# Hand-over from the output projection to the first MLP layer: weight sums of the first pair, order of the activation pieces, and placement of the last residual transposes

A Trainium2 kernel in Tile, reviewed for correctness before it was run.

## The reference

~~~python
import math
import jax, jax.numpy as jnp
from jax import lax
import numpy as np
D_MODEL = 2048
BATCH = 1
SEQ = 512
DEPTH = 1
CHUNK = 64
N_MIXERS = 4
CONV_KERNEL = 31
LN_EPS = 1e-5
RWKV_HEAD_DIM = 64
RWKV_HEADS = D_MODEL // RWKV_HEAD_DIM
DECAY_LORA = 96
AAA_LORA = 96
GATE_LORA = 256
GN_EPS = 64e-5
SHORT_KERNEL = 3
FOX_HEAD_DIM = 128
FOX_HEADS = D_MODEL // FOX_HEAD_DIM
Q_BLOCK = 128
D_FF = 4 * D_MODEL
RMS_EPS = 1e-6
kernel_name = "hybrid_conformer_rwkv7_shortconv_fox_trunk"
def _n_layers_of(m):
    return (DEPTH - m + N_MIXERS - 1) // N_MIXERS
def rmsnorm(x, g):
    xf = x.astype(jnp.float32)
    y = xf * lax.rsqrt(jnp.mean(xf * xf, axis=-1, keepdims=True) + RMS_EPS)
    return (y * g.astype(jnp.float32)).astype(x.dtype)
def layernorm(x, g, b):
    xf = x.astype(jnp.float32)
    mu = jnp.mean(xf, axis=-1, keepdims=True)
    var = jnp.mean(jnp.square(xf - mu), axis=-1, keepdims=True)
    y = (xf - mu) * lax.rsqrt(var + LN_EPS)
    return (y * g.astype(jnp.float32) + b.astype(jnp.float32)).astype(x.dtype)
def causal_dwconv(x, w):
    K = w.shape[0]
    return lax.conv_general_dilated(
        x, w[:, None, :].astype(x.dtype), window_strides=(1,), padding=[(K - 1, 0)],
        dimension_numbers=('NWC', 'WIO', 'NWC'), feature_group_count=x.shape[-1])
def conformer_conv(h, w_in, b_in, dw, dw_b, ln_g, ln_b, w_out, b_out):
    u = h @ w_in + b_in
    val, gate = jnp.split(u, 2, axis=-1)
    u = val * jax.nn.sigmoid(gate)
    u = causal_dwconv(u, dw) + dw_b
    u = jax.nn.silu(layernorm(u, ln_g, ln_b))
    return u @ w_out + b_out
def rwkv7_time_mix(h, mu, w_rkv, w0, w1, w2, a0, a1, a2, g1, g2, k_k, k_a, r_k, gn_g, gn_b, w_o):
    B, T, D = h.shape
    H, N = RWKV_HEADS, RWKV_HEAD_DIM
    f32 = jnp.float32
    xx = jnp.pad(h, ((0, 0), (1, 0), (0, 0)))[:, :T] - h
    xr, xw, xk, xv, xa, xg = (h + xx * mu[i] for i in range(6))
    r = xr @ w_rkv[0]
    k = xk @ w_rkv[1]
    v = xv @ w_rkv[2]
    w = -jax.nn.softplus(-(w0 + jnp.tanh(xw @ w1) @ w2).astype(f32)) - 0.5
    a = jax.nn.sigmoid(a0 + (xa @ a1) @ a2)
    g = jax.nn.sigmoid(xg @ g1) @ g2
    kk = (k * k_k).astype(f32).reshape(B, T, H, N)
    kk = kk / jnp.maximum(jnp.sqrt(jnp.sum(kk * kk, axis=-1, keepdims=True)), 1e-12)
    k = k * (1 + (a - 1) * k_a)
    def heads(t):
        return t.astype(f32).reshape(B, T, H, N)
    r_h, k_h, v_h, a_h = heads(r), heads(k), heads(v), heads(a)
    decay = jnp.exp(-jnp.exp(w)).reshape(B, T, H, N)
    def to_chunks(t):
        return t.transpose(1, 0, 2, 3).reshape(T // CHUNK, CHUNK, B, H, N)
    xs = tuple(to_chunks(t) for t in (r_h, decay, k_h, v_h, -kk, kk * a_h))
    def frame_step(S, inp):
        r_t, w_t, k_t, v_t, a_t, b_t = inp
        sa = jnp.einsum('bhij,bhj->bhi', S, a_t)
        S = S * w_t[:, :, None, :] + sa[..., None] * b_t[:, :, None, :] + v_t[..., None] * k_t[:, :, None, :]
        y = jnp.einsum('bhij,bhj->bhi', S, r_t)
        return S, y
    def chunk_step(S, chunk):
        return lax.scan(frame_step, S, chunk)
    S0 = jnp.zeros((B, H, N, N), f32)
    _, y = lax.scan(chunk_step, S0, xs)
    y = y.reshape(T, B, H, N).transpose(1, 0, 2, 3)
    mean = jnp.mean(y, axis=-1, keepdims=True)
    var = jnp.mean(jnp.square(y - mean), axis=-1, keepdims=True)
    y = ((y - mean) * lax.rsqrt(var + GN_EPS)).reshape(B, T, D) * gn_g.astype(f32) + gn_b.astype(f32)
    bonus = (jnp.sum(r_h * k_h * r_k.astype(f32), axis=-1, keepdims=True) * v_h).reshape(B, T, D)
    y = (y + bonus).astype(h.dtype)
    return (y * g) @ w_o
def short_conv(h, w_in, conv_w, w_out):
    u = h @ w_in
    gate_b, gate_c, hv = jnp.split(u, 3, axis=-1)
    z = causal_dwconv(gate_c * hv, conv_w)
    return (gate_b * z) @ w_out
def fox_attention(h, w_qkvf, b_f, w_o):
    B, T, D = h.shape
    H, Dh = FOX_HEADS, FOX_HEAD_DIM
    f32 = jnp.float32
    u = h @ w_qkvf
    def heads(t):
        return t.reshape(B, T, H, Dh).transpose(0, 2, 1, 3)
    q, k, v = heads(u[..., :D]), heads(u[..., D:2 * D]), heads(u[..., 2 * D:3 * D])
    log_f = jax.nn.log_sigmoid((u[..., 3 * D:] + b_f).astype(f32))
    c = jnp.cumsum(log_f, axis=1).transpose(0, 2, 1)
    scale = 1.0 / math.sqrt(Dh)
    outs = []
    for blk in range(T // Q_BLOCK):
        q0 = blk * Q_BLOCK
        q1 = q0 + Q_BLOCK
        s = jnp.einsum('bhqd,bhkd->bhqk', q[:, :, q0:q1], k[:, :, :q1]).astype(f32) * scale
        s = s + c[:, :, q0:q1, None] - c[:, :, None, :q1]
        mask = (q0 + jnp.arange(Q_BLOCK))[:, None] >= jnp.arange(q1)[None, :]
        s = jnp.where(mask, s, -jnp.inf)
        p = jax.nn.softmax(s, axis=-1).astype(v.dtype)
        outs.append(jnp.einsum('bhqk,bhkd->bhqd', p, v[:, :, :q1]))
    o = jnp.concatenate(outs, axis=2).transpose(0, 2, 1, 3).reshape(B, T, D)
    return o @ w_o
def sq_relu_mlp(h, w1, w2):
    return jnp.square(jax.nn.relu(h @ w1)) @ w2
def setup_inputs(seed: int = 0) -> dict:
    key = jax.random.key(seed)
    ks = iter(jax.random.split(key, 48))
    D = D_MODEL
    nA, nB, nC, nD = (_n_layers_of(m) for m in range(N_MIXERS))
    H, N = RWKV_HEADS, RWKV_HEAD_DIM
    def nrm(shape, scale):
        return jax.random.normal(next(ks), shape, jnp.float32) * scale
    def gain(shape):
        return 1.0 + nrm(shape, 0.02)
    inp = {}
    inp["x"] = nrm((BATCH, SEQ, D), 1.0)
    inp["norm1_g"] = gain((DEPTH, D))
    inp["norm2_g"] = gain((DEPTH, D))
    inp["mlp_w1"] = nrm((DEPTH, D, D_FF), D ** -0.5)
    inp["mlp_w2"] = nrm((DEPTH, D_FF, D), D_FF ** -0.5)
    inp["cc_w_in"] = nrm((nA, D, 2 * D), D ** -0.5)
    inp["cc_b_in"] = nrm((nA, 2 * D), 0.02)
    inp["cc_dw"] = nrm((nA, CONV_KERNEL, D), CONV_KERNEL ** -0.5)
    inp["cc_dw_b"] = nrm((nA, D), 0.02)
    inp["cc_ln_g"] = gain((nA, D))
    inp["cc_ln_b"] = nrm((nA, D), 0.02)
    inp["cc_w_out"] = nrm((nA, D, D), D ** -0.5)
    inp["cc_b_out"] = nrm((nA, D), 0.02)
    inp["rw_mu"] = jax.random.uniform(next(ks), (nB, 6, D), jnp.float32)
    inp["rw_w_rkv"] = nrm((nB, 3, D, D), D ** -0.5)
    inp["rw_w0"] = jax.random.uniform(next(ks), (nB, D), jnp.float32, -6.0, -1.0)
    inp["rw_w1"] = nrm((nB, D, DECAY_LORA), D ** -0.5)
    inp["rw_w2"] = nrm((nB, DECAY_LORA, D), 0.5 * DECAY_LORA ** -0.5)
    inp["rw_a0"] = nrm((nB, D), 0.02)
    inp["rw_a1"] = nrm((nB, D, AAA_LORA), D ** -0.5)
    inp["rw_a2"] = nrm((nB, AAA_LORA, D), AAA_LORA ** -0.5)
    inp["rw_g1"] = nrm((nB, D, GATE_LORA), D ** -0.5)
    inp["rw_g2"] = nrm((nB, GATE_LORA, D), GATE_LORA ** -0.5)
    inp["rw_k_k"] = 0.85 + nrm((nB, D), 0.1)
    inp["rw_k_a"] = 1.0 + nrm((nB, D), 0.1)
    inp["rw_r_k"] = nrm((nB, H, N), 0.1)
    inp["rw_gn_g"] = gain((nB, D))
    inp["rw_gn_b"] = nrm((nB, D), 0.02)
    inp["rw_w_o"] = nrm((nB, D, D), D ** -0.5)
    inp["sc_w_in"] = nrm((nC, D, 3 * D), D ** -0.5)
    inp["sc_conv_w"] = nrm((nC, SHORT_KERNEL, D), SHORT_KERNEL ** -0.5)
    inp["sc_w_out"] = nrm((nC, D, D), D ** -0.5)
    w_qkv = nrm((nD, D, 3 * D), D ** -0.5)
    w_f = nrm((nD, D, FOX_HEADS), 0.1 * D ** -0.5)
    inp["fx_w_qkvf"] = jnp.concatenate([w_qkv, w_f], axis=-1)
    inp["fx_b_f"] = jax.random.uniform(next(ks), (nD, FOX_HEADS), jnp.float32, 1.0, 5.0)
    inp["fx_w_o"] = nrm((nD, D, D), D ** -0.5)
    inp["final_g"] = gain((D,))
    return inp
def reference(x, norm1_g, norm2_g, mlp_w1, mlp_w2,
              cc_w_in, cc_b_in, cc_dw, cc_dw_b, cc_ln_g, cc_ln_b, cc_w_out, cc_b_out,
              rw_mu, rw_w_rkv, rw_w0, rw_w1, rw_w2, rw_a0, rw_a1, rw_a2, rw_g1, rw_g2,
              rw_k_k, rw_k_a, rw_r_k, rw_gn_g, rw_gn_b, rw_w_o,
              sc_w_in, sc_conv_w, sc_w_out,
              fx_w_qkvf, fx_b_f, fx_w_o, final_g):
    for i in range(DEPTH):
        m, j = i % N_MIXERS, i // N_MIXERS
        h = rmsnorm(x, norm1_g[i])
        if m == 0:
            y = conformer_conv(h, cc_w_in[j], cc_b_in[j], cc_dw[j], cc_dw_b[j],
                               cc_ln_g[j], cc_ln_b[j], cc_w_out[j], cc_b_out[j])
        elif m == 1:
            y = rwkv7_time_mix(h, rw_mu[j], rw_w_rkv[j], rw_w0[j], rw_w1[j], rw_w2[j],
                               rw_a0[j], rw_a1[j], rw_a2[j], rw_g1[j], rw_g2[j],
                               rw_k_k[j], rw_k_a[j], rw_r_k[j], rw_gn_g[j], rw_gn_b[j], rw_w_o[j])
        elif m == 2:
            y = short_conv(h, sc_w_in[j], sc_conv_w[j], sc_w_out[j])
        else:
            y = fox_attention(h, fx_w_qkvf[j], fx_b_f[j], fx_w_o[j])
        x = x + y
        x = x + sq_relu_mlp(rmsnorm(x, norm2_g[i]), mlp_w1[i], mlp_w2[i])
    return rmsnorm(x, final_g)
_drawn_inputs = setup_inputs
def setup_inputs(seed=0):
    import zlib
    import numpy as np
    out = dict(_drawn_inputs(seed))
    spreads = {}
    factors = {'norm1_g': 4.382,
     'norm2_g': 3.318,
     'cc_b_in': 4.415,
     'cc_ln_g': 4.163,
     'cc_ln_b': 5.001,
     'cc_b_out': 3.082,
     'final_g': 8.082,
     'cc_dw_b': 6.826}
    for name, (base, spread) in spreads.items():
        noise = np.random.default_rng([zlib.crc32(name.encode()), seed]).standard_normal(out[name].shape)
        drawn = base * np.exp(spread * noise) if base else spread * noise
        out[name] = __import__('jax').numpy.asarray(drawn.astype(out[name].dtype))
    for name, factor in factors.items():
        out[name] = (out[name] * factor).astype(out[name].dtype)
    return out
~~~

## The kernel before

This version passed the check below.

Parts that the change does not touch are left out, as marked.

~~~python
from contextlib import ExitStack
import numpy as np
import concourse.bacc as bacc
import concourse.bass as bass
import concourse.tile as tile
from concourse import mybir
from concourse._compat import with_exitstack
from concourse.bass_utils import run_bass_kernel_spmd
from concourse.masks import make_identity
F32 = mybir.dt.float32
F32R = mybir.dt.float32r
AF = mybir.ActivationFunctionType
ALU = mybir.AluOpType
PSUM = bass.MemoryType.PSUM
P = 128
T = 512
D = 2048
FF = 8192
NT = D // P
NTOK = T // P
KC = 31
LN_EPS = 1e-5
RMS_EPS = 1e-6
GROUP = 8
NG = FF // P // GROUP
POOL_TAPS = 6
FILL = 120
LAST_POOL = 8
PE_TAPS = (16, 16)
ACT_TAPS = (7, 3)
GATE_A = 15
GATE_B = 5
B_STEPS = (3, 2)
B_ACT = (1, 1)
B_PE = (3, 6)
B_SUMS = (11, 13, 14)
B_DONE = 11
B_FROM = (3, 2)
C_EMIT = (3,)
AHEAD_OUT = (7, 9, 10, 11)
FIRST_POOL = 7
STAT_AT = 13
ROW_AT = 3
SQ_AT = (10, 12, 14, 15)
SQ_DVE = ()
LO_W0 = "vvvvvvgg"
LO_A = "ggggvvgggvvvgvgg"
LO_B = "gvgvgvgvgvgvgvgv"
LO_C = "vvvg"
BLOCKS = ("11", "12", "21", "22")
LOADS = {"P1": ("11",), "P2": ("21",), "P3": (), "P4": (), "P5": ("12",), "P6": ("22",), "P7": ()}
ORDER = [("P1", 0), ("P5", 0), ("P2", 0), ("P1", 1), ("P5", 1), ("P2", 1), ("P6", 0), ("P6", 1), ("P3", 0), ("P7", 0),
         ("P7", 1), ("P3", 1), ("P4", 0), ("P4", 1)]
FIRST = ("P1", "P5", "P6", "P2", "P7", "P3", "P4")
LEFT = {"P1": 0, "P4": 1, "P2": 2, "P5": 3, "P6": 4, "P7": 5, "P3": 6}
FORE = 1024
BANK = {"P1": "X", "P6": "X", "P7": "X", "P4": "X", "P5": "Y", "P3": "Y", "P2": "Z"}
READS = {"P1": "11", "P6": "12", "P7": "22", "P4": "21", "P5": "22", "P3": "12", "P2": "11"}
OPENS = ("P1", "P5", "P2")
LO_POOL = ("P2",)
SLOTS = 7
FETCH = ((0, 2), (0, 6), (0, 10), (1, 12))
V_G1, V_G2, V_BV, V_BG, V_DWB, V_LNG, V_LNB, V_BOUT = (16 * i for i in range(8))
V_DW = 128
V_END = V_DW + KC * NT
HT = T // 2
@with_exitstack
def trunk(ctx: ExitStack, tc: tile.TileContext, xT, x2d, vec, fg, w_in, w_out, w1s, w2s, w2b, out):
    nc = tc.nc
    const = ctx.enter_context(tc.tile_pool(name="const", bufs=1))
    tmp = ctx.enter_context(tc.tile_pool(name="tmp", bufs=10))
    eps_rms = const.tile([P, 1], F32, name="eps_rms")
    root0 = const.tile([P, 1], F32, name="root0")
    shift = const.tile([P, T], F32, name="shift")
    big = ctx.enter_context(tc.tile_pool(name="big", bufs=8))
    wts = ctx.enter_context(tc.tile_pool(name="wts", bufs=4))
    left = ExitStack()
    sides = left.enter_context(tc.tile_pool(name="sides", bufs=16))
    ctx.enter_context(tc.tile_pool(name="fill", bufs=1, side="right")).tile([P, FILL], F32, name="fill")
    right = ExitStack()
    early = right.enter_context(tc.tile_pool(name="early", bufs=1, side="right"))
    gone = ExitStack()
    fore = gone.enter_context(tc.tile_pool(name="fore", bufs=1, side="right"))
    dram = ctx.enter_context(tc.tile_pool(name="dram", bufs=1, space=bass.MemoryType.DRAM))
    psm = ctx.enter_context(tc.tile_pool(name="psm", bufs=6, space=PSUM))
    psx = ctx.enter_context(tc.tile_pool(name="psx", bufs=2, space=PSUM))
    def bank(tag="mm"):
        return (psm if tag == "mm" else psx).tile([P, 512], F32, tag=tag, name=tag)
    def engine(letter):
        return nc.vector if letter == "v" else nc.gpsimd
    class Plain:
        def __init__(self, src, eng):
            self.src, self.eng = src, eng
        def load(self):
            pass
        def sum(self):
            pass
        def make(self, hi, lo, cut=None):
            raw = wts.tile([P, 1024], F32, tag="raw", name="raw", bufs=4)
            if self.eng is None:
                nc.sync.dma_start(out=raw, in_=self.src)
                nc.scalar.copy(out=hi, in_=raw)
                for sl in (slice(0, 512), slice(512, 1024)):
                    st = bank("ax")
                    nc.scalar.copy(out=st, in_=hi[:, sl].bitcast(F32))
                    nc.vector.tensor_tensor(out=lo[:, sl], in0=raw[:, sl], in1=st, op=ALU.subtract)
                return
            for sl in (slice(0, cut), slice(cut, 1024)) if cut else (slice(0, 1024),):
                nc.sync.dma_start(out=raw[:, sl], in_=self.src[:, sl])
                nc.scalar.copy(out=hi[:, sl], in_=raw[:, sl])
                (nc.vector if sl.stop == cut else self.eng).tensor_tensor(out=lo[:, sl], in0=raw[:, sl], in1=hi[:, sl].bitcast(F32), op=ALU.subtract)
    class Lead(Plain):
        raw = None
        def load(self):
            if self.raw is None:
                self.raw = wts.tile([P, 1024], F32, tag="raw", name="raw", bufs=4)
                nc.sync.dma_start(out=self.raw, in_=self.src)
        def make(self, hi, lo):
            nc.scalar.copy(out=hi, in_=self.raw)
            self.eng.tensor_tensor(out=lo, in0=self.raw, in1=hi.bitcast(F32), op=ALU.subtract)
    class Sums:
        def __init__(self, src):
            self.src = src
            self.raw = {}
        def buffer(self, b):
            pool, tag, n = (wts, "raw", 4) if b in ("22", "5") else (big, "rb", 8)
            return pool.tile([P, 1024], F32, tag=tag, name=f"b{b}", bufs=n)
        def get(self, b, hs):
            if (b, hs) not in self.raw:
                self.raw[b, hs] = t = self.buffer(b)
                nc.sync.dma_start(out=t, in_=self.src[BLOCKS.index(b), hs])
            return self.raw[b, hs]
    class Factor:
        def __init__(self, sums, product, hs):
            self.sums, self.product, self.hs = sums, product, hs
        def load(self):
            for b in LOADS[self.product]:
                self.sums.get(b, self.hs)
        def sum(self):
            raw, hs = self.sums.raw, self.hs
            def less(to, x, y):
                nc.gpsimd.tensor_tensor(out=raw[to, hs], in0=raw[x, hs], in1=raw[y, hs], op=ALU.subtract)
                return raw[to, hs]
            if self.product == "P1":
                self.s = raw["11", hs]
            elif self.product == "P2":
                self.s = raw["21", hs]
            elif self.product == "P3":
                self.s = raw["22", hs]
            elif self.product == "P5":
                raw["5", hs] = self.sums.buffer("5")
                self.s = less("5", "12", "11")
            elif self.product == "P6":
                self.s = less("11", "22", "5")
            elif self.product == "P7":
                self.s = less("12", "22", "12")
            else:
                self.s = less("21", "21", "11")
        def make(self, hi, lo):
            nc.scalar.copy(out=hi, in_=self.s)
            if self.product in LO_POOL:
                nc.gpsimd.tensor_tensor(out=lo, in0=self.s, in1=hi.bitcast(F32), op=ALU.subtract)
                return
            for sl in (slice(0, 512), slice(512, 1024)):
                st = bank("ax")
                nc.scalar.copy(out=st, in_=hi[:, sl].bitcast(F32))
                nc.vector.tensor_tensor(out=lo[:, sl], in0=self.s[:, sl], in1=st, op=ALU.subtract)
    class Early:
        def __init__(self, src, raw, product):
            self.src, self.raw, self.product = src, raw, product
        def load(self):
            for b in {"P1": ("11", "12"), "P5": ("22",), "P6": ("21",)}.get(self.product, ()):
                if b not in self.raw:
                    pool, tag, n = (wts, "raw", 4) if b[0] == "1" else (big, "rb", 8)
                    self.raw[b] = t = pool.tile([P, 1024], F32, tag=tag, name=f"b{b}", bufs=n)
                    nc.sync.dma_start(out=t, in_=self.src[BLOCKS.index(b)])
        def sum(self):
            pass
        def make(self, hi, lo):
            raw = self.raw
            halves = (slice(0, 512), slice(512, 1024))
            def block(b):
                nc.scalar.copy(out=hi, in_=raw[b])
                nc.gpsimd.tensor_tensor(out=lo, in0=raw[b], in1=hi.bitcast(F32), op=ALU.subtract)
            def summed(x):
                for i, sl in enumerate(halves):
                    nc.scalar.copy(out=hi[:, sl], in_=work[x][i])
                    nc.vector.tensor_tensor(out=lo[:, sl], in0=work[x][i], in1=hi[:, sl].bitcast(F32), op=ALU.subtract)
            def less(to, x, y):
                for i, sl in enumerate(halves):
                    a, b = (work[z][i] if z in work else raw[z][:, sl] for z in (x, y))
                    nc.vector.tensor_tensor(out=work[to][i], in0=a, in1=b, op=ALU.subtract)
            if self.product == "P1":
                block("11")
                for i, sl in enumerate(halves):
                    nc.scalar.copy(out=work["A"][i], in_=raw["12"][:, sl])
                less("B", "A", "11")
            elif self.product == "P5":
                summed("B")
                less("A", "22", "B")
            elif self.product == "P6":
                summed("A")
            elif self.product == "P2":
                block("21")
                less("B", "A", "11")
            elif self.product == "P7":
                summed("B")
            elif self.product == "P3":
                block("22")
                less("A", "21", "A")
            else:
                summed("A")
    class Stream:
        AHEAD = 4
        LOAD = 3
        SUM = 0
        def __init__(self, items):
            self.items = items
            self.made = []
            self.summed = 0
        def emit(self, cut=None):
            i = len(self.made)
            for x in self.items[i : i + self.LOAD + 1]:
                x.load()
            while self.summed < min(i + self.SUM + 1, len(self.items)):
                self.items[self.summed].sum()
                self.summed += 1
            hi = wts.tile([P, 1024], F32R, tag="wh", name="wh")
            lo = wts.tile([P, 1024], F32R, tag="wl", name="wl")
            self.items[i].make(hi, lo, **({"cut": cut} if cut else {}))
            self.made.append((hi, lo))
        def get(self, i):
            while len(self.made) < min(i + 1 + self.AHEAD, len(self.items)):
                self.emit()
            return self.made[i]
    items = []
    for j in range(NT):
        items += [Plain(w_in[j, c], engine(LO_W0[4 * j + c]) if j < 2 else nc.gpsimd) for c in range(4)]
    for q in range(4):
        items += [Plain(w_out[q, c], None if q == 3 and c in (5, 7) else nc.gpsimd) for c in range(0 if q else 4, 8)]
    NPAIR = FF // P // 2
    LASTS = NPAIR - GROUP // 4
    for n in range(NPAIR):
        raw = {}
        items += [Early(w1s[n], raw, x) for x in FIRST]
    items += [Lead(w2b[0, n], nc.gpsimd) for n in range(4)]
    for g in range(NG):
        for q in range(2):
            sums = Sums(w2s[g, q])
            items += [Factor(sums, *x) for x in ORDER if x[1] == 0 or g < NG - 1]
    stream = Stream(items)
    cursor = [0]
    work = {}
    def chunk():
        got = stream.get(cursor[0])
        cursor[0] += 1
        return got
    v = early.tile([P, V_END], F32, name="v")
# ... lines 259 to 261 left out
    ident = early.tile([P, P], F32, name="ident")
    ones = early.tile([P, 1], F32, name="ones")
    early.tile([P, 8], F32, name="fill2")
    nc.vector.memset(ones, 1.0)
    mean1 = fore.tile([P, P], F32, name="mean1")
# ... lines 267 to 269 left out
    NU = 3
    us = [fore.tile([P, KC - 1 + T], F32, name=f"u{i}") for i in range(NU)]
    for u in us:
        nc.vector.memset(u[:, : KC - 1], 0.0)
    def inv_sqrt(var, eps_tile, eps, n):
        s = tmp.tile([P, n], F32, tag="st", name="s")
        nc.scalar.activation(out=s, in_=var, func=AF.Sqrt, bias=eps_tile, scale=1.0)
        y = tmp.tile([P, n], F32, tag="st", name="y")
        nc.vector.reciprocal(out=y, in_=s)
        ve = tmp.tile([P, n], F32, tag="st", name="ve")
        nc.vector.tensor_scalar(out=ve, in0=var, scalar1=eps, scalar2=-0.5, op0=ALU.add, op1=ALU.mult)
        yy = tmp.tile([P, n], F32, tag="st", name="yy")
        nc.vector.tensor_tensor(out=yy, in0=y, in1=y, op=ALU.mult)
        nc.vector.tensor_tensor(out=yy, in0=yy, in1=ve, op=ALU.mult)
        r = tmp.tile([P, n], F32, tag="st", name="r")
# ... lines 285 to 291 left out
    def split_scaled(src, g, name):
        hi = sides.tile([P, T], F32R, tag="hh", name=f"{name}h")
        lo = sides.tile([P, T], F32R, tag="hl", name=f"{name}l")
        nc.scalar.activation(out=hi, in_=src, func=AF.Copy, scale=g)
        nc.vector.scalar_tensor_tensor(out=lo, in0=src, scalar=g, in1=hi.bitcast(F32), op0=ALU.mult, op1=ALU.subtract)
        return hi, lo
    def mm3(ps, w, x, first, last, **how):
        (wh, wl), (xh, xl) = w, x
        nc.tensor.matmul(out=ps, lhsT=wh, rhs=xh, start=first, stop=False, **how)
        nc.tensor.matmul(out=ps, lhsT=wh, rhs=xl, start=False, stop=False, **how)
        nc.tensor.matmul(out=ps, lhsT=wl, rhs=xh, start=False, stop=last, **how)
    acc1 = early.tile([P, T], F32, name="acc1")
    acc2 = fore.tile([P, T], F32, name="acc2")
    xt = [early.tile([P, T], F32, tag="xa", bufs=16, name=f"xt{k}") for k in range(NT)]
# ... lines 306 to 319 left out
    def gate(j):
        pv, pg = pvg[j]
        tg = early.tile([P, T], F32, tag="t", name="tg", bufs=4)
        nc.vector.tensor_tensor(out=tg, in0=row1, in1=pg, op=ALU.mult)
        nc.vector.tensor_tensor(out=pv, in0=row1, in1=pv, op=ALU.mult)
        sig = early.tile([P, T], F32, tag="t", name="sig", bufs=4)
# ... lines 326 to 331 left out
    def d_tile(j):
        if j // 2 not in two:
            two[j // 2] = big.tile([P, 2 * T], F32, tag="rb", name="d")
        return two[j // 2][:, j % 2 * T :][:, :T]
    def conv(j, pool_taps, beside=None):
# ... lines 337 to 341 left out
        for k in range(pool_taps):
            a, w = tap(k)
            prod = fore.tile([P, T], F32, tag="prod", name="prod", bufs=3)
# ... lines 345 to 352 left out
            if pacc is None:
                pacc = fore.tile([P, T], F32, tag="pacc", name="pacc", bufs=2)
# ... lines 355 to 373 left out
    def sums(j):
# ... lines 375 to 382 left out
        else:
            nc.gpsimd.tensor_tensor(out=acc1, in0=acc1, in1=dj, op=ALU.add)
            sq = early.tile([P, T], F32, tag="t", name="sq", bufs=4)
# ... lines 386 to 392 left out
    with tc.manual_schedule():
        stream.AHEAD = 0
        sq_acc = bank("ax")
        ms = tmp.tile([P, NTOK], F32, tag="st", name="ms")
        def squares(b):
            t = big.tile([P, 2 * T], F32, tag="rb", name="xs")
# ... lines 399 to 405 left out
        for k in range(NT):
# ... lines 407 to 417 left out
            elif k < NT // 2:
                sq = early.tile([P, T], F32, tag="t", name="sq", bufs=4)
# ... lines 420 to 433 left out
        mq = tmp.tile([P, NTOK], F32, tag="st", name="mq")
# ... lines 435 to 442 left out
        for k in range(NT):
            if k == ROW_AT:
                row1 = fore.tile([P, T], F32, tag="row", name="row1", bufs=1)
# ... lines 446 to 454 left out
    def out_ahead(c):
        raw = wts.tile([P, 1024], F32, tag="raw", name="raw", bufs=4)
        nc.sync.dma_start(out=raw, in_=w_out[0, c])
        for i in range(2):
            r = raw[:, i * 512 : (i + 1) * 512]
            hi = early.tile([P, 512], F32R, tag="xa", bufs=16, name="oh")
            lo = early.tile([P, 512], F32R, tag="xa", bufs=16, name="ol")
# ... lines 462 to 464 left out
    diags = fore.tile([P, max(*PE_TAPS, 1), P], F32, tag="dg", name="dg", bufs=1)
# ... lines 466 to 476 left out
    H = T // 2
# ... lines 478 to 480 left out
    class Half:
        def __init__(self, s):
            self.s = s
            self.sl = slice(s * H, (s + 1) * H)
# ... lines 485 to 498 left out
        def gate(self):
            tg = early.tile([P, H], F32, tag="t", name="tg", bufs=4)
            nc.vector.tensor_tensor(out=tg, in0=row1[:, self.sl], in1=self.pg[:, :H], op=ALU.mult)
            sig = early.tile([P, H], F32, tag="t", name="sig", bufs=4)
# ... lines 503 to 507 left out
        def act_taps(self, lo, hi):
            for k in range(lo, hi):
                a, w = self.tap(k)
                prod = fore.tile([P, H], F32, tag="prod", name="prod", bufs=3)
                nc.scalar.activation(out=prod, in_=a, func=AF.Copy, scale=w)
                if k == 0:
                    self.pacc = fore.tile([P, H], F32, tag="pah", name="pah", bufs=2)
# ... lines 515 to 522 left out
        def dve_taps(self):
# ... lines 524 to 543 left out
            if self.np:
                nc.vector.tensor_tensor(out=dj, in0=dj, in1=self.pe[:, :H], op=ALU.add)
        def cols(self, base, src, first, last):
            for b in range(2):
                o = b * P + (self.s * H if src.shape[-1] == T else 0)
# ... lines 549 to 554 left out
        def square(self):
            self.sq = early.tile([P, H], F32, tag="t", name="sq", bufs=4)
            nc.scalar.activation(out=self.sq, in_=dl[:, self.sl], func=AF.Square)
        def small(self, name):
            return tmp.tile([P, 2], F32, tag="st", name=name)
        def moments(self):
            m2 = tmp.tile([P, 4], F32, tag="st", name="m2")
# ... lines 562 to 589 left out
    class Norm:
        def __init__(self, k, halves, lo_eng):
            if len(vs) == k:
                vs.append((sides.tile([P, T], F32R, tag="hh", name="vh"), sides.tile([P, T], F32R, tag="hl", name="vl")))
# ... lines 594 to 601 left out
        def scale(self):
# ... lines 603 to 605 left out
            self.v = early.tile([P, H * len(self.halves)], F32, tag="t", name="vj", bufs=4)
# ... lines 607 to 610 left out
    def pipeline(norms, after):
# ... lines 612 to 621 left out
        after(i)
    def out_mm(ps, w, k, sl, first, last):
        wh, wl = w
        hi, lo = vs[k]
# ... lines 626 to 629 left out
    with tc.manual_schedule():
        stream.AHEAD = 0
        held = [chunk() for _ in range(4)]
        A, B = Half(0), Half(1)
# ... lines 634 to 654 left out
        sq14 = early.tile([P, T], F32, tag="t", name="sq", bufs=4)
# ... lines 656 to 714 left out
        def after_b(k):
            out_mm(ps, wo[k], k, B.sl, False, k == NT - 1)
            if k < 8:
                for i in (2 * k, 2 * k + 1):
                    xr.append(early.tile([P, T], F32, tag="xa", bufs=16, name=f"xr{i}"))
                    nc.sync.dma_start(out=xr[i], in_=xT[:, i, :])
        pipeline([Norm(k, (B,), engine(LO_B[k])) for k in range(NT)], after_b)
        for _ in range(4):
            stream.emit()
    xt = xr
    gone.close()
    yr = right.enter_context(tc.tile_pool(name="yr", bufs=8, side="right", reuse_waits="tile"))
    prep = gone.enter_context(tc.tile_pool(name="prep", bufs=2, side="right", reuse_waits="tile"))
    HOME = {"P1": (sides, "hh", 16), "P5": (sides, "hh", 16), "P2": (sides, "hl", 16), "P6": (sides, "hl", 16),
            "P7": (early, "xa", 16), "P3": (early, "xa", 16), "P4": (yr, "y4", 8)}
    y = {}
    parts = {}
    acc = [[dram.tile([P, 512], F32, name=f"x2_{b}_{n}") for n in range(4)] for b in range(NTOK)]
    ss, r2 = shift[:, :20], shift[:, 20:24]
    first, second = slice(0, HT), slice(HT, T)
    sub = ALU.subtract
    def scaled(j, to):
        nc.scalar.activation(out=to, in_=xt[j], func=AF.Copy, scale=col(V_G2, j))
        parts[j] = to
    def y_sums(p, names, pool=None):
        if ("s", p) not in parts:
            t = pool.tile([P, 4 * HT], F32, tag="rb", name="ysums") if pool is big else prep.tile([P, 4 * HT], F32, tag="ysums", name="ysums", bufs=1)
            parts["s", p] = dict(zip(("s3", "s1", "s2", "s4"), (t[:, i * HT : (i + 1) * HT] for i in range(4))))
        s = parts["s", p]
        even, odd = parts[2 * p], parts.get(2 * p + 1)
        for x in names:
            if x == "s1":
                nc.vector.tensor_tensor(out=s["s1"], in0=even[:, first], in1=odd[:, first], op=ALU.add)
            elif x == "s2":
                nc.vector.tensor_tensor(out=s["s2"], in0=s["s1"], in1=even[:, second], op=sub)
            elif x == "s3":
                nc.vector.tensor_tensor(out=s["s3"], in0=even[:, second], in1=even[:, first], op=sub)
            else:
                nc.vector.tensor_tensor(out=s["s4"], in0=odd[:, second], in1=s["s2"], op=sub)
    def pieces(p, products):
        for x in products:
            pool, tag, n = (early, "t", 4) if p > 5 and x in ("P7", "P3") else HOME[x]
            t = pool.tile([P, T], F32R, tag=tag, name="y", bufs=n)
            if x in ("P1", "P2", "P4"):
                f = parts[2 * p + (x != "P1")][:, first if x == "P4" else second]
            else:
                f = parts["s", p][{"P5": "s1", "P6": "s2", "P7": "s3", "P3": "s4"}[x]]
            nc.scalar.copy(out=t[:, :HT], in_=f)
            nc.vector.tensor_tensor(out=t[:, HT:], in0=f, in1=t[:, :HT].bitcast(F32), op=sub)
            y[p, x] = t
    def residual(tiles, rows, pt, pool=early):
        n, width = tiles[0] // 4, len(tiles) * P
        for i, b in enumerate(rows):
            for j, x in enumerate(tiles):
                nc.tensor.transpose(out=pt[:, i * width + j * P :][:, :P], in_=xt[x][:, b * P : (b + 1) * P], identity=ident)
        if pool is early:
            x2, sq = (early.tile([P, 512], F32, tag="t", name=x, bufs=4) for x in ("x2", "sq"))
        else:
            t = prep.tile([P, 2 * T], F32, tag="x", name="x2")
            x2, sq = t[:, :T], t[:, T:]
        nc.scalar.copy(out=x2, in_=pt)
        for i, b in enumerate(rows):
            sl = slice(i * width, (i + 1) * width)
            nc.scalar.dma_start(out=acc[b][n][:, tiles[0] % 4 * P :][:, :width], in_=x2[:, sl])
            k = 5 * b + n + (tiles[0] % 4) // 2
            nc.scalar.activation(out=sq[:, sl], in_=pt[:, sl], func=AF.Square, accum_out=ss[:, k : k + 1])
    def evacuate(j, ps):
        nc.vector.scalar_tensor_tensor(out=xt[j], in0=ps, scalar=col(V_BOUT, j), in1=xt[j], op0=ALU.add, op1=ALU.add)
    def beside(q, c):
        j = 4 * q - 4
        if c == 2:
            for i in range(4):
                scaled(j + i, xt[j + i])
            y_sums(j // 2, ("s3", "s1", "s2", "s4"), big)
        elif c == 3:
            y_sums(j // 2 + 1, ("s3", "s1", "s2", "s4"), big)
        elif c in (4, 5):
            pieces(j // 2 + c - 4, ("P4",))
        if q == 3:
            pieces(c, ("P1", "P2", "P5", "P6", "P7", "P3"))
    with tc.manual_schedule():
        for n in range(4):
            evacuate(n, ps[n])
        for q in range(1, 4):
            ps = [bank() for _ in range(4)]
            stream.AHEAD = 3 if q < 3 else 2
            for c in range(8 if q < 3 else 6):
                w = chunk()
                for i in range(2):
                    k = 2 * c + i
                    out_mm(ps, [x[:, i * 512 : (i + 1) * 512] for x in w], k, slice(0, T), k == 0, k == NT - 1)
                    if c < 2:
                        residual(range(4 * q - 4, 4 * q), (k,), bank("ax"))
                beside(q, c)
            if q < 3:
                for n in range(4):
                    evacuate(4 * q + n, ps[n])
        work["A"], work["B"] = [bank() for _ in range(2)], [bank("ax") for _ in range(2)]
        stream.AHEAD = 0
        ends = [chunk() for _ in range(2)]
        xs = [prep.tile([P, 2 * T], F32, tag="x", name="xs") for _ in range(2)]
        for n in range(4):
            for k in range(12, NT):
                wh, wl = (x[:, k % 2 * 512 + n * P :][:, :P] for x in ends[k // 2 - 6])
                hi, lo = vs[k]
                for a, x in ((wh, hi), (wl, hi), (wh, lo)):
                    nc.tensor.matmul(out=ps[n], lhsT=a, rhs=x, start=False, stop=k == NT - 1 and x is lo)
            if n == 3:
                pieces(6, ("P1",))
                pieces(7, ("P1",))
            evacuate(12 + n, ps[n])
            if n < 2:
                scaled(12 + n, xs[0][:, n * T : (n + 1) * T])
            if n == 0:
                stream.emit()
            elif n == 1:
                y_sums(6, ("s1", "s2", "s3", "s4"), big)
                pieces(6, ("P4",))
            elif n == 2:
                scaled(14, xs[1][:, :T])
                y_sums(7, ("s3",))
                stream.emit()
        pieces(6, ("P5", "P6", "P2"))
        scaled(15, xs[1][:, T:])
        y_sums(7, ("s1", "s2"))
        pieces(7, ("P5", "P6", "P2"))
        stream.emit()
        y_sums(7, ("s4",))
        spill = [dram.tile([P, 2, 7 * HT], F32, name=f"spill{n}") for n in range(NPAIR)]
        pairs = {}
        slots = []
        def fetch(n, sl=slice(0, 7 * HT)):
            i = n % SLOTS
            if n not in pairs:
                pairs[n] = tuple(slots[i].tile([P, 7 * HT], F32R, tag=f"{x}{i}", name=x, bufs=1) for x in ("ah", "al"))
            for h in range(2):
                nc.sync.dma_start(out=pairs[n][h][:, sl].bitcast(F32), in_=spill[n][:, h, sl])
        class Squares:
            def __init__(self, n):
                self.n = n
                self.a = big.tile([P, 4 * HT], F32, tag="rb", name="four")
                self.block = dict(zip(("21", "11", "22", "12"), (self.a[:, i * HT : (i + 1) * HT] for i in range(4))))
            def relu(self):
                nc.scalar.activation(out=self.a, in_=self.a, func=AF.Relu)
            def square(self):
                nc.scalar.activation(out=self.a, in_=self.a, func=AF.Square)
            def home(self, tag, x):
                if self.n < LASTS:
                    return stage.tile(list(x.shape), F32R, tag=f"{tag}{x.shape[-1]}", name=tag)
                pool, t = (big, "rb") if self.n == LASTS else (wts, "raw")
                return pool.tile(list(x.shape), F32R, tag=t, name=tag, bufs=8 if pool is big else 4)
            def high(self):
# ... lines 867 to 870 left out
                if self.n < LASTS:
                    t = big.tile([P, 4 * HT], F32, tag="rb", name="sums")
                    s1, s2, s3, s4 = (t[:, i * HT : (i + 1) * HT] for i in range(4))
                    x = self.block
                    nc.gpsimd.tensor_tensor(out=s1, in0=x["21"], in1=x["22"], op=ALU.add)
                    nc.gpsimd.tensor_tensor(out=s2, in0=s1, in1=x["11"], op=sub)
                    nc.gpsimd.tensor_tensor(out=s3, in0=x["11"], in1=x["21"], op=sub)
                    nc.gpsimd.tensor_tensor(out=s4, in0=x["12"], in1=s2, op=sub)
                    self.parts.append((t, slice(3 * HT, 7 * HT)))
            def high_sums(self):
# ... lines 881 to 883 left out
            def low(self, i):
                if i < len(self.parts):
                    x = self.parts[i][0]
                    self.lo = self.home("sl", x)
                    nc.gpsimd.tensor_tensor(out=self.lo, in0=x, in1=self.hi[i].bitcast(F32), op=sub)
            def store(self, i, h):
                if i < len(self.parts) and self.n != LASTS:
                    nc.scalar.dma_start(out=spill[self.n][:, h, self.parts[i][1]], in_=(self.lo if h else self.hi[i]).bitcast(F32))
            def step(self, i):
# ... lines 893 to 909 left out
        late = ExitStack()
        stream.AHEAD = 3
        banks = {x: bank() for x in "0YZ1"}
        before = None
        for n in range(NPAIR):
            now = None
            for i, product in enumerate(FIRST):
                w = chunk()
                where = {"X": str(n % 2)}.get(BANK[product], BANK[product])
                x = banks[where]
                for p in range(8):
                    t = y[p, product]
                    wh, wl = (h[:, p * P : (p + 1) * P] for h in w)
                    nc.tensor.matmul(out=x, lhsT=wh, rhs=t, start=product in OPENS and p == 0, stop=p == 7, skip_group_check=True)
                    nc.tensor.matmul(out=x[:, :HT], lhsT=wl, rhs=t[:, :HT], start=False, stop=p == 7, skip_group_check=True)
                if now is None:
                    now = Squares(n)
                to = now.block[READS[product]]
                if product in ("P2", "P7", "P3"):
                    nc.vector.tensor_tensor(out=to, in0=x[:, :HT], in1=to, op=ALU.add)
                else:
                    nc.scalar.copy(out=to, in_=x[:, :HT])
                nc.vector.tensor_tensor(out=to, in0=x[:, HT:], in1=to, op=ALU.add)
                if before:
                    before.step(i)
                if n == 0:
                    if i < 2:
                        residual((12, 13), (2 * i, 2 * i + 1), banks["1Z"[i]], prep)
                        pieces(6 + i, ("P7", "P3"))
                    elif i == 2:
                        pieces(7, ("P4",))
                    elif i in (3, 5):
                        residual((14, 15), (i - 3, i - 2), banks["1"], prep)
                    elif i == 6:
                        gone.close()
                        stage = gone.enter_context(tc.tile_pool(name="stage", bufs=1, side="right", reuse_waits="tile"))
                        nc.vector.tensor_reduce(out=r2, in_=ss.rearrange("p (b n) -> p b n", n=5), axis=mybir.AxisListType.X, op=ALU.add)
                        nc.vector.tensor_scalar(out=r2, in0=r2, scalar1=1.0 / D, scalar2=RMS_EPS, op0=ALU.mult, op1=ALU.add)
                        nc.vector.reciprocal(out=r2, in_=r2)
                if n == NPAIR - 1:
                    if i == 3:
                        left.close()
                        gone.close()
                        slots += [ctx.enter_context(tc.tile_pool(name="slots", bufs=1, reuse_waits="tile"))] * 2
                        slots += [late.enter_context(tc.tile_pool(name="slots2", bufs=1, reuse_waits="tile"))] * 2
# ... lines 955 to 961 left out
        slots += [late.enter_context(tc.tile_pool(name="slots3", bufs=1, reuse_waits="tile"))] * (SLOTS - 4)
        res = ctx.enter_context(tc.tile_pool(name="res", bufs=1, side="right", reuse_waits="tile"))
        xres = late.enter_context(tc.tile_pool(name="xres", bufs=2, reuse_waits="tile"))
        x2 = {}
        for n in range(4):
            w = chunk()
            for b in range(NTOK):
# ... lines 969 to 972 left out
                x2[b, n] = res.tile([P, 512], F32, name=f"acc{b}{n}")
                nc.vector.tensor_scalar(out=x2[b, n], in0=ps, scalar1=r2[:, b : b + 1], scalar2=None, op0=ALU.mult)
            for i in ((0, 1), (2, 3, 4), (5,), ())[n]:
                before.step(i)
        stream.SUM, stream.LOAD = 2, 5
        six = [bank() for _ in range(6)]
    back = [(b, n) for n in range(4) for b in range(NTOK)]
    waits = []
    def residual_back(step):
        if step % 7 == 2 and back:
            b, n = back.pop(0)
            t = xres.tile([P, 512], F32, name="xb")
            nc.sync.dma_start(out=t, in_=acc[b][n])
            waits.append((x2[b, n], t))
        elif step % 7 == 5 and waits:
            x, t = waits.pop(0)
            nc.gpsimd.tensor_tensor(out=x, in0=x, in1=t, op=ALU.add)
    def add(b, n, ps, cs=slice(0, 512)):
        t = x2[b, n][:, cs]
        nc.vector.scalar_tensor_tensor(out=t, in0=ps, scalar=r2[:, b : b + 1], in1=t, op0=ALU.mult, op1=ALU.add)
        return t
    def seven(g, q, halves):
        order = "XYZ" if q else "ZYX"
        banks = {x: six[2 * i : 2 * i + 2] for i, x in enumerate(order)}
        for step, (product, hs) in enumerate(ORDER):
            if hs == halves:
                continue
            w = chunk()
            for i in range(2):
                sl = slice(i * 512, (i + 1) * 512)
                for s in range(2):
                    o = LEFT[product] * HT + s * P
                    left = tuple(y[:, o : o + P] for y in pairs[4 * g + 2 * hs + i])
                    mm3(banks[BANK[product]][s], left, tuple(y[:, sl] for y in w), product in OPENS and hs == 0 and i == 0,
                        hs == halves - 1 and i == 1, skip_group_check=True)
            if hs == halves - 1:
                row, col = (int(y) - 1 for y in READS[product])
                for s in range(2):
                    add((2 if row == 0 else 0) + s, 2 * q + col, banks[BANK[product]][s])
            if 0 < g < NG - 1:
                residual_back(step)
# ... lines 1014 to 1017 left out
    with tc.manual_schedule():
# ... lines 1019 to 1023 left out
        lasts = ctx.enter_context(tc.tile_pool(name="lasts", bufs=1, reuse_waits="tile"))
        wl2 = []
        for q in range(2):
            if q == 0:
                a = [lasts.tile([P, 2 * T], F32R, name=x) for x in ("ah", "al")]
                for y in range(2):
                    nc.sync.dma_start(out=a[y].bitcast(F32), in_=spill[NPAIR - 1][:, y, : 2 * T])
            for step in seven(NG - 1, q, 1):
                if step in (0, 6):
                    n = 2 * q + step // 6
                    raw = wts.tile([P, 1024], F32, tag="raw", name="raw", bufs=4)
                    nc.sync.dma_start(out=raw, in_=w2b[1, n])
                elif step in (2, 9):
                    wh, wl = (lasts.tile([P, 1024], F32R, tag=f"{x}{n}", name=x) for x in ("w2h", "w2l"))
                    nc.scalar.copy(out=wh, in_=raw)
                    nc.gpsimd.tensor_tensor(out=wl, in0=raw, in1=wh.bitcast(F32), op=ALU.subtract)
                    wl2.append((wh, wl))
    fgt = []
    for i in range(2):
        t = wts.tile([P, 1024], F32, tag="raw", name="fgt", bufs=4)
        nc.scalar.dma_start(out=t, in_=fg[i * 1024 : (i + 1) * 1024].partition_broadcast(P))
        fgt += [t[:, :512], t[:, 512:]]
    class Row:
        def __init__(self, b):
# ... lines 1048 to 1051 left out
            self.ss = tmp.tile([P, 5], F32, tag="st", name="ss")
        def piece(self, i, cs):
# ... lines 1054 to 1059 left out
            sq = big.tile([P, 1024], F32, tag="rb", name="sq", bufs=8)
# ... lines 1061 to 1065 left out
        def total(self):
            self.t, self.root, self.y, self.ve, self.r = (tmp.tile([P, 1], F32, tag="st", name=f"r{i}") for i in range(5))
# ... lines 1068 to 1103 left out
def kernel(x, norm1_g, norm2_g, mlp_w1, mlp_w2, cc_w_in, cc_b_in, cc_dw, cc_dw_b, cc_ln_g, cc_ln_b,
# ... lines 1105 to 1128 left out
    args = [nc.dram_tensor(f"in_{n}", a.shape, mybir.dt.from_np(a.dtype), kind="ExternalInput").ap() for n, a in arrays.items()]
    out = nc.dram_tensor("out_0", (T, D), F32, kind="ExternalOutput").ap()
# ... lines 1131 to 1135 left out
~~~

## The change

The change aims to let TensorE pass from the tail of the output projection into the first MLP pair without waiting for weights or activation pieces. For pair 0, GpSimd forms the two Winograd weight sums ahead of time in SBUF, so P1 and P5 are split before the tail matmuls and P6 right after them. The pieces of the last two activation groups are cut more nearly in the order in which the products need them. P4 of group 6 moves into the first pair's loop; P7, P3, P4 of group 7 and the four residual transposes, already there, are placed anew, on PSUM banks that are free there.

~~~diff
--- before.py
+++ after.py
@@ -55,8 +55,9 @@
 LEFT = {"P1": 0, "P4": 1, "P2": 2, "P5": 3, "P6": 4, "P7": 5, "P3": 6}
 FORE = 1024
 BANK = {"P1": "X", "P6": "X", "P7": "X", "P4": "X", "P5": "Y", "P3": "Y", "P2": "Z"}
 READS = {"P1": "11", "P6": "12", "P7": "22", "P4": "21", "P5": "22", "P3": "12", "P2": "11"}
+RESIDUAL = {0: ((12, 13), (0, 1), "1"), 2: ((12, 13), (2, 3), "1"), 4: ((14, 15), (0, 1), "Z"), 5: ((14, 15), (2, 3), "1")}
 OPENS = ("P1", "P5", "P2")
 LO_POOL = ("P2",)
 SLOTS = 7
 FETCH = ((0, 2), (0, 6), (0, 10), (1, 12))
@@ -165,20 +166,26 @@
                 st = bank("ax")
                 nc.scalar.copy(out=st, in_=hi[:, sl].bitcast(F32))
                 nc.vector.tensor_tensor(out=lo[:, sl], in0=self.s[:, sl], in1=st, op=ALU.subtract)
     class Early:
-        def __init__(self, src, raw, product):
-            self.src, self.raw, self.product = src, raw, product
+        def __init__(self, src, raw, product, first):
+            self.src, self.raw, self.product, self.first = src, raw, product, first
         def load(self):
             for b in {"P1": ("11", "12"), "P5": ("22",), "P6": ("21",)}.get(self.product, ()):
                 if b not in self.raw:
                     pool, tag, n = (wts, "raw", 4) if b[0] == "1" else (big, "rb", 8)
                     self.raw[b] = t = pool.tile([P, 1024], F32, tag=tag, name=f"b{b}", bufs=n)
                     nc.sync.dma_start(out=t, in_=self.src[BLOCKS.index(b)])
         def sum(self):
             pass
+        def ahead(self):
+            raw = self.raw
+            for to, x, y in (("5", "12", "11"), ("6", "22", "5")):
+                raw[to] = big.tile([P, 1024], F32, tag="rb", name=f"t{to}", bufs=8)
+                nc.gpsimd.tensor_tensor(out=raw[to], in0=raw[x], in1=raw[y], op=ALU.subtract)
         def make(self, hi, lo):
             raw = self.raw
+            six = "6" if self.first else "A"
             halves = (slice(0, 512), slice(512, 1024))
             def block(b):
                 nc.scalar.copy(out=hi, in_=raw[b])
                 nc.gpsimd.tensor_tensor(out=lo, in0=raw[b], in1=hi.bitcast(F32), op=ALU.subtract)
@@ -189,9 +196,11 @@
             def less(to, x, y):
                 for i, sl in enumerate(halves):
                     a, b = (work[z][i] if z in work else raw[z][:, sl] for z in (x, y))
                     nc.vector.tensor_tensor(out=work[to][i], in0=a, in1=b, op=ALU.subtract)
-            if self.product == "P1":
+            if self.first and self.product in ("P1", "P5", "P6"):
+                block({"P1": "11", "P5": "5", "P6": "6"}[self.product])
+            elif self.product == "P1":
                 block("11")
                 for i, sl in enumerate(halves):
                     nc.scalar.copy(out=work["A"][i], in_=raw["12"][:, sl])
                 less("B", "A", "11")
@@ -201,14 +210,14 @@
             elif self.product == "P6":
                 summed("A")
             elif self.product == "P2":
                 block("21")
-                less("B", "A", "11")
+                less("B", six, "11")
             elif self.product == "P7":
                 summed("B")
             elif self.product == "P3":
                 block("22")
-                less("A", "21", "A")
+                less("A", "21", six)
             else:
                 summed("A")
     class Stream:
         AHEAD = 4
@@ -241,9 +250,9 @@
     NPAIR = FF // P // 2
     LASTS = NPAIR - GROUP // 4
     for n in range(NPAIR):
         raw = {}
-        items += [Early(w1s[n], raw, x) for x in FIRST]
+        items += [Early(w1s[n], raw, x, n == 0) for x in FIRST]
     items += [Lead(w2b[0, n], nc.gpsimd) for n in range(4)]
     for g in range(NG):
         for q in range(2):
             sums = Sums(w2s[g, q])
@@ -812,34 +821,29 @@
         work["A"], work["B"] = [bank() for _ in range(2)], [bank("ax") for _ in range(2)]
         stream.AHEAD = 0
         ends = [chunk() for _ in range(2)]
         xs = [prep.tile([P, 2 * T], F32, tag="x", name="xs") for _ in range(2)]
+        items[cursor[0]].ahead()
+        stream.emit()
+        stream.emit()
         for n in range(4):
             for k in range(12, NT):
                 wh, wl = (x[:, k % 2 * 512 + n * P :][:, :P] for x in ends[k // 2 - 6])
                 hi, lo = vs[k]
                 for a, x in ((wh, hi), (wl, hi), (wh, lo)):
                     nc.tensor.matmul(out=ps[n], lhsT=a, rhs=x, start=False, stop=k == NT - 1 and x is lo)
-            if n == 3:
-                pieces(6, ("P1",))
+            evacuate(12 + n, ps[n])
+            scaled(12 + n, xs[n // 2][:, n % 2 * T :][:, :T])
+            if n == 1:
+                y_sums(6, ("s1", "s2", "s3", "s4"), big)
+                pieces(6, ("P1", "P5"))
+            elif n == 2:
                 pieces(7, ("P1",))
-            evacuate(12 + n, ps[n])
-            if n < 2:
-                scaled(12 + n, xs[0][:, n * T : (n + 1) * T])
-            if n == 0:
-                stream.emit()
-            elif n == 1:
-                y_sums(6, ("s1", "s2", "s3", "s4"), big)
-                pieces(6, ("P4",))
-            elif n == 2:
-                scaled(14, xs[1][:, :T])
+                pieces(6, ("P6", "P2"))
                 y_sums(7, ("s3",))
-                stream.emit()
-        pieces(6, ("P5", "P6", "P2"))
-        scaled(15, xs[1][:, T:])
+        stream.emit()
         y_sums(7, ("s1", "s2"))
         pieces(7, ("P5", "P6", "P2"))
-        stream.emit()
         y_sums(7, ("s4",))
         spill = [dram.tile([P, 2, 7 * HT], F32, name=f"spill{n}") for n in range(NPAIR)]
         pairs = {}
         slots = []
@@ -932,16 +936,18 @@
                 nc.vector.tensor_tensor(out=to, in0=x[:, HT:], in1=to, op=ALU.add)
                 if before:
                     before.step(i)
                 if n == 0:
-                    if i < 2:
-                        residual((12, 13), (2 * i, 2 * i + 1), banks["1Z"[i]], prep)
-                        pieces(6 + i, ("P7", "P3"))
-                    elif i == 2:
+                    if i == 0:
+                        pieces(6, ("P4",))
+                    elif i in (1, 3):
+                        pieces(6 + i // 2, ("P7", "P3"))
+                    elif i == 4:
                         pieces(7, ("P4",))
-                    elif i in (3, 5):
-                        residual((14, 15), (i - 3, i - 2), banks["1"], prep)
-                    elif i == 6:
+                    if i in RESIDUAL:
+                        tiles, rows, free = RESIDUAL[i]
+                        residual(tiles, rows, banks[free], prep)
+                    if i == 6:
                         gone.close()
                         stage = gone.enter_context(tc.tile_pool(name="stage", bufs=1, side="right", reuse_waits="tile"))
                         nc.vector.tensor_reduce(out=r2, in_=ss.rearrange("p (b n) -> p b n", n=5), axis=mybir.AxisListType.X, op=ALU.add)
                         nc.vector.tensor_scalar(out=r2, in0=r2, scalar1=1.0 / D, scalar2=RMS_EPS, op0=ALU.mult, op1=ALU.add)
~~~

## The check

The check is the build for the chip, then a run in the instruction-level simulator with its race detector on. The run must end, and the outputs must be finite and agree with the reference within bounds. The ways it can end:

A. it passes
B. a data race: two accesses to the same memory (SBUF, PSUM or DRAM) that nothing orders, a PSUM bank conflict among them
C. a semaphore race: a wait that different increments can meet, or an increment or clear that is not ordered with a wait and can change what the wait sees
D. deadlock or hang: instructions wait on each other for ever, whether the build finds the cycle, the simulator stops, or the run times out
E. NaN or inf turns up in an output or on the way
F. wrong values: finite, but they differ from the reference by more than the check allows
G. a read of memory that was never written or still holds another tile's data, or an access out of bounds
H. the build refuses the kernel: no space, an operand or instruction that the hardware rules do not allow, or a check of the builder such as low-precision accumulation
I. the chip stops the program with an error

## The review, before the run

**Slots of `sides` (least trust).**
- Tag `hh` has 16 slots. After q=3, c=5, pieces P1 and P5 of groups 0–5 hold 12, and the high parts of `vs[12..15]` hold the other 4.
- The new `pieces(6, ("P1", "P5"))` runs at n == 1, but `for k in range(12, NT)` reads those four tiles until n == 3. The old code cut its first `hh` piece only after the n == 3 matmuls.
- `pieces(7, ("P1",))` and `pieces(6, ("P6", "P2"))` at n == 2 meet the same shortage in `hh` and `hl`.
- So ScalarE must wait for TensorE matmuls that come later in the code. Those matmuls (n = 2, 3) need only `ends` (already made), `vs` and `ps`. They need nothing from ScalarE or VectorE after the blocked copy.
- With order kept per engine there is no cycle: TensorE finishes, `vs[12..15]` are released, and ScalarE goes on. VectorE's later evacuations are only delayed.
- If `manual_schedule` instead took all engines in one code order, the build would report a deadlock. The visible code does not settle this.

**Weight sums of pair 0.**
- `ahead()` reads "12", "11" and "22". The emit of item 91 (the last `Plain`) loads items 91–94, so all three and "21" are requested by then. `items[cursor[0]]` is item 92, which is P1 of pair 0.
- Algebra: "5" = 12−11, "6" = 22−"5", B = "6"−11, A = 21−"6". These equal the old values, in the same fp32 operations.
- A is now first written in P3's make and read by P4. B is first written in P2's make and read by P7. Both halves are written before they are read. Pair 1 still uses "A".

**Slots elsewhere.**
- `wh`/`wl` (4 each): two `ends` plus P1 and P5 make four. P6 is emitted after the loop, when `ends` is free.
- `rb` (8): 22, 21, 5, 6, `ysums` of group 6 and Squares 0 make six at most. The next pair's 22 is loaded at i=2, after 5 and `ysums` have gone. Safe.
- `raw` (4): "12" goes after `ahead`, "11" after P2's make, and the next pair loads at i=1. Safe.
- `mm` (6): four `ps` plus two free; then banks 0, 1, Y, Z and two for A. The evacuations precede the need. Safe.
- `prep` tag "x" (2): `xs[0]` ends with `pieces(6, ("P4",))`, just before the first residual. The residual at i=2 reuses that same slot, because `xs[1]` lives until `pieces(7, ("P4",))` at i=4. The old code already needed such reuse at i=1, so slots are not handed out by strict rotation.
- `t` (4) holds exactly the P7 and P3 pieces of groups 6 and 7; `y4` (8) holds the eight P4 pieces. Safe.

**PSUM banks of the residuals.** For n=0 the products use bank 0, Y and Z. Bank "1" is idle, so i = 0, 2, 5 are safe. Z belongs to P2 at i=3 and VectorE reads it there; the transposes at i=4 follow, ordered by Tile. Pair 1 reopens both "1" and Z with `start`, because P1 and P2 are in `OPENS`. Bits left by the transposes do no harm.

**Pieces before use.** P1 exists before the loop; P5, P6 and P2 also do. P7 and P3 of group 7 are made at i=3, before P7 at i=4. P4 of group 7 is made at i=4, before i=6. `parts[14]` and `parts[15]` are scaled before their sums.

**Residual coverage.** Rows 0–3 of tiles (12,13) and (14,15) all appear in `RESIDUAL`, so all 20 columns of `ss` are written before `tensor_reduce` at i=6. `xt[12..15]` are not scaled in place, and `prep` closes after its last user.

**Hardware rules.** GpSimd touches only SBUF in `ahead` and `block`; VectorE's sums for B and A take SBUF inputs. Semaphores come from Tile, with no hand-written counts.

Chances: A 0.56, B 0.03, C 0.01, D 0.31, E 0.01, F 0.03, G 0.02, H 0.02, I 0.01.

Forecast: A.

## The result

The version passed the check.

## An earlier try

An earlier version of this change deadlocked:

~~~text
DeadlockException: Deadlock detected!
Tile x2_5319 (needed by I-5320, InstTensorCopy from kernel.py::784) is waiting for a slot of tag 'x' of pool 'prep' (bufs=2); all of that tag's slots are held by xs_5146, xs_5147.
If the tiles on a line above must be live at the same time, raise bufs= for their tag or give some of them another tag.
  line 1137, in kernel: with tile.TileContext(nc) as tc:
~~~

From that version to this one:

~~~diff
--- before.py
+++ after.py
@@ -931,28 +931,28 @@
                 to = now.block[READS[product]]
                 if product in ("P2", "P7", "P3"):
                     nc.vector.tensor_tensor(out=to, in0=x[:, :HT], in1=to, op=ALU.add)
                 else:
                     nc.scalar.copy(out=to, in_=x[:, :HT])
                 nc.vector.tensor_tensor(out=to, in0=x[:, HT:], in1=to, op=ALU.add)
                 if before:
                     before.step(i)
                 if n == 0:
-                    if i in RESIDUAL:
-                        tiles, rows, free = RESIDUAL[i]
-                        residual(tiles, rows, banks[free], prep)
                     if i == 0:
                         pieces(6, ("P4",))
                     elif i in (1, 3):
                         pieces(6 + i // 2, ("P7", "P3"))
                     elif i == 4:
                         pieces(7, ("P4",))
-                    elif i == 6:
+                    if i in RESIDUAL:
+                        tiles, rows, free = RESIDUAL[i]
+                        residual(tiles, rows, banks[free], prep)
+                    if i == 6:
                         gone.close()
                         stage = gone.enter_context(tc.tile_pool(name="stage", bufs=1, side="right", reuse_waits="tile"))
                         nc.vector.tensor_reduce(out=r2, in_=ss.rearrange("p (b n) -> p b n", n=5), axis=mybir.AxisListType.X, op=ALU.add)
                         nc.vector.tensor_scalar(out=r2, in0=r2, scalar1=1.0 / D, scalar2=RMS_EPS, op0=ALU.mult, op1=ALU.add)
                         nc.vector.reciprocal(out=r2, in_=r2)
                 if n == NPAIR - 1:
                     if i == 3:
                         left.close()
                         gone.close()
~~~

## Which parts matter

Each of these was run through the same check:

- the change without its part at lines 193 to 205 (from `if self.product == "P1":`) of the kernel before: passed the check

## Why

**The slots of `sides` (counted from the code; the pass decides).**
- Tag `hh` has 16 slots. The last output quarter runs `pieces(c, ("P1", "P2", "P5", "P6", "P7", "P3"))` for c = 0..5. P1 and P5 then hold 12 slots, and the high parts of `vs[12..15]` hold the other four.
- `pieces(6, ("P1", "P5"))` at n == 1 therefore waits until some `vs` tile is released. The releasing reads are the n == 3 matmuls, which stand later in the code but on TensorE.
- Those matmuls need only `ends`, `vs` and `ps[n]`. `AHEAD` of 2 in that quarter has already made `ends` by c = 5, and each n has its own bank, so TensorE needs no evacuation to go on.
- The wait clears, so a wait on later work of another engine is accepted here. The slip would be to let a tail matmul depend on ScalarE or VectorE work queued behind the blocked copy; that would close a cycle (not run).

**The slots of `prep`, tag "x" (decided by the earlier try).**
- `bufs=2`, and `xs[0]` and `xs[1]` fill both. The last reader of `xs[0]` is `pieces(6, ("P4",))`, through `parts[13]`. The last reader of `xs[1]` is `pieces(7, ("P4",))` at i = 4.
- In the earlier try the residual of i = 0 stood before `pieces(6, ("P4",))`. The waiter, the copy that first writes `x2`, came first in code. The P4 copy that reads `xs[0]` came after it, also on ScalarE, and the VectorE subtraction that reads `xs[0]` last needs that copy's output. The build reported that both slots were held by `xs` tiles.
- Now the piece is cut first, `xs[0]` ends, and the residual takes its slot. At i = 2 the first `x2` has no later user than its own DMAs and squares, so its slot serves again.
- The two cases differ in what the release needs. Here it needed a later copy on the waiter's own engine, and the build found a deadlock; for `sides` it needed only later TensorE matmuls, and the version passed.

**The weight sums of pair 0.**
- Items 0–91 are the 64 input and 28 output chunks, so `items[cursor[0]]` is P1 of pair 0. The emit of item 91 loads items 91–94, so blocks 11, 12 and 22, which `ahead()` reads, are requested by then, and so is 21. With `LOAD` at 1, block 22 would be missing from `raw` (not run).
- "5" is 12 − 11 and "6" is 22 − "5", the same sums as the old B and A.
- The run without lines 193–205 passed. There P1, P5, P6 and P2 of pair 0 take the old route, with the sums in `work`, while `less("A", "21", six)` still reads the "6" from `ahead()`. The two routes are interchangeable within the check's bounds, and the pass does not hang on the new branch.

**PSUM banks of the residuals.**
- For n = 0, X is bank "0", so bank "1" is idle at i = 0, 2 and 5. Z serves P2 alone, at i = 3, and is read there before the transposes of i = 4.
- Y would have been wrong between P5 and P3, because P3 adds to P5's sum (not run).
- The Trainium skill's PSUM page says that a matmul opening a group clears the written-bits of its bank. Pair 1 opens "1" with P1 and Z with P2, so what the transposes leave does not matter.

**Coverage.** `RESIDUAL` names rows 0–3 for both tile pairs, so all columns of `ss` are written before the `tensor_reduce` at i = 6.

**Not settled.** No run isolates the `sides` wait or the bank choice. The rules of `tc.manual_schedule()` are not printed; the failure and the passes bound them. No time is shown, so whether TensorE waits less is open.

## On a chip

The pass leaves speed open, which is what the change is about: the Trainium skill's SBUF page says that a GpSimd instruction that reads SBUF and a VectorE instruction with two SBUF inputs block each other, and `ahead()` can put such GpSimd work beside VectorE's pieces. Nothing shown is a run on a chip.

## The review in hindsight

The forecast was right. The step that decided it is the one on `sides`: the blocked ScalarE copy waits for matmuls that "need nothing from ScalarE or VectorE after the blocked copy", so the wait is not circular. The review rightly kept the other reading open, since the visible code does not define the schedule's order; it is the only deadlock the review names, and the pass closed it.

The review also found the line on which the earlier try had failed: "`xs[0]` ends with `pieces(6, ("P4",))`, just before the first residual." It took the order as safe, which it is; the earlier try shows that the swapped order deadlocks, with the waiting copy ahead of ScalarE's own later copy.

The algebra of the weight sums ("These equal the old values") agrees with the run that left out lines 193–205 and mixed the two routes.

## What to carry to other kernels

When pieces of work are reordered around a tag whose slots are all taken, find the remaining readers of each holder, the engines they run on and what each of them waits for. In the runs above, a wait that needed a later reader queued behind the waiter on the same engine deadlocked at build; a wait on later matmuls of TensorE, which needed nothing back, passed. Where a new tile reuses the slot of an operand, and the operand's last use is queued on the waiter's own engine or needs work queued behind the waiter, place that last use before the new tile's first write.
